# A change to a kernel

A Trainium2 kernel in raw Bass. Each change is traced through the code before it is run; then its result is given, and at the end why.

## The inputs

From the reference program:

~~~python
D_MODEL = 1024
BATCH = 1
SEQ = 256
DEPTH = 1
A_HEADS = 8
A_HEAD_DIM = 128
IDX_HEADS = 8
IDX_DIM = 64
TOPK_MAX = 256
Q_BLOCK = 128
REL_BUCKETS = 32
REL_MAX_DIST = 128
B_HEADS = 8
B_HEAD_DIM = D_MODEL // B_HEADS
B_CHUNK = 64
C_HEADS = 4
C_QK_DIM = 256
C_V_DIM = 512
C_CHUNK = 128
N_GROUPS = 4
EXPERTS_PER_GROUP = 8
N_EXPERTS = N_GROUPS * EXPERTS_PER_GROUP
EXPERT_TOPK = 2
D_EXPERT = 512
EPS = 1e-6
A_WIDTH = A_HEADS * A_HEAD_DIM
B_WIDTH = B_HEADS * B_HEAD_DIM
C_QK_WIDTH = C_HEADS * C_QK_DIM
C_V_WIDTH = C_HEADS * C_V_DIM
IN_SPLITS = (A_WIDTH, A_WIDTH, A_WIDTH, IDX_HEADS * IDX_DIM, IDX_DIM, IDX_HEADS,
             B_WIDTH, B_WIDTH, B_WIDTH, B_WIDTH,
             C_QK_WIDTH, C_QK_WIDTH, C_V_WIDTH, C_V_WIDTH,
             D_MODEL, D_MODEL, D_MODEL)
N_IN = sum(IN_SPLITS)
DEPTH_2 = 2
N_A = DEPTH_2 // 2
N_B = DEPTH_2 - N_A
D_FF = ((8 * D_MODEL // 3 + 127) // 128) * 128
FFN_RES_SCALE = 0.5
D_A = 2 * D_MODEL
CHUNK = 128
SGU_GROUPS = 8
def setup_inputs(seed=0):
    out = dict(first_inputs(seed))
    for name, value in second_inputs(seed + 1).items():
        if name != "x":
            out[name + "_2"] = value
    return out
def setup_inputs(seed=0):
    import zlib
    import numpy as np
    out = dict(_drawn_inputs(seed))
    spreads = {}
    factors = {'norm2_g': 2.765,
     'hgrn_norm_g': 4.145,
     'router_group_b': 64.0,
     'router_expert_b': 8.0,
     'ffn_norm_2': 3.866,
     'mix_norm_2': 3.916,
     'a_ln_g_2': 33.074,
     'a_ln_b_2': 32.238,
     'a_b_s_2': 4.81,
     'kv_norm_2': 20.349,
     'final_norm_2': 8.328}
    for name, (base, spread) in spreads.items():
        noise = np.random.default_rng([zlib.crc32(name.encode()), seed]).standard_normal(out[name].shape)
        drawn = base * np.exp(spread * noise) if base else spread * noise
        out[name] = jnp.asarray(drawn.astype(out[name].dtype))
    for name, factor in factors.items():
        out[name] = (out[name] * factor).astype(out[name].dtype)
    return out
~~~

## The kernel

This version passes the check below. Parts that the changes do not touch are left out, as marked.

~~~python
from contextlib import ExitStack
import numpy as np
import concourse.bass as bass
from concourse import mybir
F32 = mybir.dt.float32
F32R = mybir.dt.float32r
U32 = mybir.dt.uint32
I32 = mybir.dt.int32
ALU = mybir.AluOpType
ACT = mybir.ActivationFunctionType
AX = mybir.AxisListType.X
NR = 5
# ... lines 13 to 16 left out
BIG = 1e30
# ... lines 18 to 41 left out
    def wait_ge(self, *key):
        if key not in self.at:
            assert self.dry, key
            return
        s, v = self.at[key]
        if self.past.get(id(s), 0) < v:
            self.past[id(s)] = v
            self.e.wait_ge(s.sem, v)
# ... lines 50 to 67 left out
        self.succ, self.final, self.raw, self.after = None, None, None, None
# ... lines 69 to 75 left out
        self.end, self.name, self.kind = info.get("end", False), info.get("name"), info.get("kind")
        self.width = info.get("width", 512)
        self.after = None
# ... lines 79 to 86 left out
def rv(ap):
    return ap.bitcast(F32R)
def v256(ap):
    return ap.rearrange("p (c n) -> p c n", n=256)
def build(nc, a, out, scr):
    with ExitStack() as ctx:
        base = (nc.sbuf_base + 31) // 32 * 32
        placed = [0]
        def mem(off, n):
            placed[0] += 1
            return nc.alloc_sbuf_tensor_at(f"m{placed[0]}", [128, n], F32, offset=base + 4 * off)[:, :]
        def hl(offh, offl, n):
            return rv(v256(mem(offh, n))), rv(v256(mem(offl, n)))
# ... lines 100 to 169 left out
        def plan_gemm2(name, W, kc, cols, evenodd=False):
            G[name] = []
            for g, c in enumerate(cols):
                for k0 in range(0, kc, 8):
                    ld = load(lambda r: r[:, 0:2048].rearrange("p (k n) -> p k n", n=256),
                              W[k0 * 128:(k0 + 8) * 128, c:c + 256].rearrange("(k p) n -> p k n", p=128))
                    for b in range(2):
                        v = ld.raw.rearrange("p (k n) -> p k n", n=256)
                        v = v[:, :, b:256:2] if evenodd else v[:, :, 128 * b:128 * b + 128]
                        G[name].append(Piece(plan, ld, v, 1024, name=name, g=g, b=b, k=k0,
                                             end=k0 + 8 == kc and (kc > 8 or b == 1)))
# ... lines 181 to 218 left out
        def plan_first():
            G["first"] = []
            def rows(name, col, half, g, n):
# ... lines 222 to 230 left out
                for i in range(n):
                    G["first"].append(Piece(plan, ld, v[:, :, 256 * i:256 * i + 256], 1024, name=name, g=g + i, k=4 * half,
                                            end=half == 1))
# ... lines 234 to 285 left out
        G["kk"] = [Piece(plan, ld, ld.raw.rearrange("p (k n) -> p k n", n=256)[:, :, 64 * j:64 * j + 64]
                         .unsqueeze(2).to_broadcast([128, 8, 2, 64]), 1024, g=j) for j in range(4)]
# ... lines 288 to 292 left out
        for half in range(2):
# ... lines 294 to 296 left out
            for q in range(2):
                for g in range(2):
                    G["bo"].append(Piece(plan, two[g], two[g].raw[:, 1024 * q:1024 * q + 1024], 1024, name="bo", g=g,
                                         k=4 * half + 2 * q, m=2, end=half == 1 and q == 1))
        plan_ffn(3)
        s, had = 0, [None] * NH
        for p in plan:
            p.before = None
            if p.ada is None:
                p.slot = s % NH
                p.H, p.L = hs[p.slot][:, 0:p.n], ls[p.slot][:, 0:p.n]
# ... lines 308 to 312 left out
        def skey(p, what):
            return (what, p.j)
        eps, cs, cols, g1, g2 = tiny(4), tiny(8), tiny(32), tiny(8), tiny(8)
# ... lines 316 to 329 left out
        n1j, n1D, n1F, n1G = mem(25248, 1024), mem(32288, 256), v256(mem(33312, 2048)), mem(32544, 512)
        hT = hl(27168, 29216, 2048)
# ... lines 332 to 346 left out
        oaT = hl(44592, 46640, 2048)
# ... lines 348 to 350 left out
        obT = hl(24864, 31264, 2048)
        cgs = mem(35872, 512)
        ocT = hl(35360, 39456, 4096)
        mgT = hl(26912, 28960, 2048)
# ... lines 355 to 358 left out
        rF = [v256(mem(o, 1024)) for o in (33312, 46624)]
        rC = mem(51424, 128)
        xs = [rv(mem(o, 2048).rearrange("p (t n) -> p t n", t=2)) for o in (26912, 28960)]
# ... lines 362 to 365 left out
        ST = rv(mem(26912, 2048)).rearrange("p (q n) -> p q n", q=NQ)
# ... lines 367 to 371 left out
        fin = [rv(mem(28960 + 512 * i, 512)) for i in range(4)]
        oX = v256(mem(37408, 2048))
        osg, ohg, oT = [[mem(39456 + 1024 * i + 512 * t, 512) for t in range(2)] for i in range(3)]
        oD, oG, of = mem(21504, 256), mem(21760, 64), osg[0]
        fg = [mem(42528, 1024), mem(43552, 1024)]
        nD, fj = mem(19456, 256), mem(19712, 1024)
        fgain = tiny(8)
        class Norm:
            def __init__(self, name, gain, src, ready, oT=35360, row=None):
# ... lines 381 to 386 stand in the diff
        def halves(what, *head):
            return [[(what, *head, t, q) for t in range(2)] for q in range(2)]
        xt = [x[:, t, :] for t in range(2)]
        nf = [Norm("f0", lambda c: fgain[:, c:c + 1], y, halves("y", NQ - 1), row=21504),
              Norm("f1", gain_of(72), xt, halves("xsg"), row=21760),
              Norm("f2", gain_of(80), xt, halves("xe", 1), row=21504),
              Norm("f3", gain_of(88), xt, halves("xb"), row=21504)]
        nm = [Norm("m0", gain_of(96), xt, halves("xe", 0)),
              Norm("m1", gain_of(104), xt, halves("xe", 2), row=21760)]
        r1 = tiny(2)
        kvT = hl(39456, 41504, 2048)
# ... lines 398 to 404 stand in the diff
        sT = hl(39456, 43552, 4096)
        kk, vv, qq = mem(27936, 1024), mem(28960, 512), mem(29472, 2048)
        gone, SLI = mem(20736, 768), mem(22016, 128)
        osT = hl(39456, 41504, 2048)
        so_ = [43552 + 1536 * i for i in range(6)] + [31904, 33440, 24864, 26400, 35360, 36896]
        sbuf = [[mem(o, 1536) for o in so_[3 * j:3 * j + 3]] for j in range(4)]
# ... lines 411 to 416 left out
        rt = {k: tmp2(4) for k in ("g1", "g2", "Gh")}
# ... lines 418 to 429 left out
        def heads(head):
            gens, h = [], 0
            while h < 8 or gens:
                if h < 8 and len(gens) < 5:
                    gens.append(head(h))
                    h += 1
                for g in list(gens):
                    if next(g, "end") == "end":
# ... lines 438 to 451 left out
        def tensor(e, w):
            ticks = Ticks()
            holder, turn = {}, {"m": 0, "s": 0}
            def take(which, *key):
                if which in turn:
                    i = 4 * (which == "s") + turn[which] % 4
                    turn[which] += 1
                else:
                    i = which
                if i in holder:
                    w.wait_ge("taken", holder[i])
                holder[i] = key
                where_is[key] = i
                return bank[i]
            def full(ins, *key):
                then_inc(ins, f"full{where_is[key]}", ("full", key))
            def used(ins, p, *keys):
                then_inc(ins, "used", skey(p, "used"),
                         *[("full", k) for k in keys])
            def three(o, s, m, first, last, skip=False):
                e.matmul(o, s[0], m[0], start=first, stop=False, skip_group_check=skip)
                e.matmul(o, s[0], m[1], start=False, stop=False, skip_group_check=skip)
                return e.matmul(o, s[1], m[0], start=False, stop=last, skip_group_check=skip)
            def walk(name):
                for p in G[name]:
                    yield p
                    ticks.tick()
            def parts(p, o, n):
                return rv(p.H)[:, o:o + n], rv(p.L)[:, o:o + n]
            def gemm1(name, X, ready, at=None):
                o = {}
                for p in walk(name):
# ... lines 484 to 486 left out
                    w.wait_ge(*skey(p, "L"))
                    for i in range(p.m):
                        k = p.k + i
                        w.wait_ge(*ready(k))
                        for t in range(2):
# ... lines 492 to 494 left out
                            ins = three(o[t][:, 0:p.width], (X[0][:, k, rows], X[1][:, k, rows]),
                                        parts(p, i * p.width, p.width), k == 0, p.end and i == p.m - 1)
                    used(ins, p, *([(name, p.g, t) for t in range(2)] if p.end else []))
            def gemm2(name, X, ready, kc=8, at="m", mid=None):
                o = {}
                for p in walk(name):
                    w.wait_ge(*skey(p, "L"))
                    if p.k == 0:
                        if kc > 8:
                            if p.b == 0:
                                o = {b: take("m", name, p.g, b) for b in range(2)}
                        elif p.b == 0:
                            o[0] = o[1] = take(at, name, p.g)
                    c = 0 if kc > 8 else 256 * p.b
                    for i in range(8):
                        k = p.k + i
                        if mid and i == 4 and p is G[name][0]:
                            mid()
                        w.wait_ge(*ready(k))
# ... lines 514 to 519 stand in the diff
                    v = src[:, i % 2, (c + i // 2) * 128:(c + i // 2 + 1) * 128]
                    o = b[:, 128 * i:128 * i + 128]
                    if D is None:
                        ins = e.transpose(o, v, K(C_ID))
                    else:
                        w.wait_ge(("f2" if key[0] == "kv" else key[0]) + "D", i % 2)
                        ins = e.matmul(o, v, D[:, 128 * (i % 2):128 * (i % 2) + 128], start=True, stop=True)
# ... lines 527 to 532 left out
            def ada(g, q):
                for p in walk(("ada", g, q)):
# ... lines 535 to 552 left out
            def first_ada(g, q):
                for p in walk(("ada", g, q)):
# ... lines 555 to 557 left out
                    for k in range(mine[g, q], 4):
                        for i in range(4):
                            e.matmul(b[:, 128 * i:128 * i + 128], p.view[:, k, 128 * i:128 * i + 128],
                                     cs[:, 4 * q + k:4 * q + k + 1].to_broadcast([128, 128]),
                                     start=q == 0 and k == mine[g, q] and i == 0, stop=False, skip_group_check=True)
            def first_sum(g):
                b = bank[where_is["ada", g]]
                w.wait_ge("ada", g, 1)
                for i in range(4):
                    ins = e.matmul(b[:, 128 * i:128 * i + 128], acc[g][:, 128 * i:128 * i + 128], K(C_ONE), start=False,
                                   stop=True, skip_group_check=True)
                full(ins, "ada", g)
            def first():
                o = {}
                for n, p in enumerate(walk("first")):
                    key = p.name, p.g
                    w.wait_ge(*skey(p, "L"))
                    if p.k == 0:
                        o[key] = take("s" if 4 <= n < 6 else "m", *key)
                    for b in range(2):
                        for i in range(4):
                            k = p.k + i
                            w.wait_ge(*h_ready(k))
                            ins = three(o[key][:, 256 * b:256 * b + 256], parts(p, 256 * i + 128 * b, 128),
                                        (hT[0][:, k, :], hT[1][:, k, :]), k == 0 and b == 0, k == 7, True)
                    used(ins, p, *([key] if p.end else []))
# ... lines 584 to 766 left out
            def w_out():
# ... lines 768 to 779 left out
                for p in walk("wo"):
                    w.wait_ge(*skey(p, "L"))
# ... lines 782 to 843 left out
            def down(q, s, b):
                for i in range(2):
                    c = 2 * (s - 4) + i
                    w.wait_ge("taken", ("et", q))
                    for n in range(2):
                        for j, ld in enumerate(XL["set", q, s]):
                            w.wait_ge(*(("ld", ld.n, i) if (q, s) == (NQ - 1, 5) else ("ld", ld.n)))
                            ins = e.matmul(b[n][32 * j:32 * j + 32, :], eT[q % 2][:, 128 * c + 32 * j:128 * c + 32 * j + 32],
                                           ld.raw[:, 1024 * i + 512 * n:1024 * i + 512 * n + 512], start=c == 0, stop=c == 3,
                                           skip_group_check=True)
# ... lines 854 to 856 left out
            def y_turn():
                for cp in range(4):
                    b = take("m", "f0", cp)
                    for i in range(4):
                        c, t = 2 * cp + i // 2, i % 2
                        w.wait_ge("y", NQ - 2, t, c // 4)
                        e.matmul(b[:, 128 * i:128 * i + 128], y[t][:, 128 * c:128 * c + 128], K(C_ID), start=i == 0, stop=False,
                                 skip_group_check=True)
# ... lines 865 to 917 left out
            def overflow():
# ... lines 919 to 926 left out
                for ex in range(32):
                    for kind in range(2):
                        b = [take(2 * kind + t, "og", ex, kind, t) for t in range(2)]
                        for h in range(2):
# ... lines 931 to 938 left out
                            then_inc(ins, "used", ("ovu", ex, 2 * kind + h), *[("full", ("og", ex, kind, t)) for t in range(2)])
# ... lines 940 to 945 left out
                    for h in range(2):
                        ld = OL[ex, 4 + h]
                        w.wait_ge("ld", ld.n)
                        for i in range(2):
                            c = 2 * h + i
                            for t in range(2):
                                w.wait_ge("taken", ("ot", ex, t))
                                for n in range(2):
                                    ins = e.matmul(acc_[2 * t + n][:, :], oT[t][:, 128 * c:128 * c + 128],
                                                   ld.raw[:, 1024 * i + 512 * n:1024 * i + 512 * n + 512],
                                                   start=ex == 0 and c == 0, stop=ex == 31 and c == 3, skip_group_check=True)
                        then_inc(ins, "used", ("ovu", ex, 4 + h), *([("full", ("oy", i)) for i in range(4)] if ex == 31 else []))
# ... lines 958 to 967 left out
            def row(N, at="s"):
                b = take(at, "row", N.name)
                for t in range(2):
                    w.wait_ge(N.name + "D", t)
                    ins = e.matmul(b[:, 128 * t:128 * t + 128], K(C_ONE), nD[:, 128 * t:128 * t + 128], start=True, stop=True)
                full(ins, "row", N.name)
            def ffn(n, then=None):
                N, fb = nf[n], fbuf[n]
                def outs(c):
                    for p in walk(f"f{n}o{c}"):
                        w.wait_ge(*skey(p, "L"))
                        w.wait_ge("fL", n, c)
# ... lines 980 to 985 left out
                        used(ins, p, *([("fo", n, c)] if p.k == 1 else []))
                def out(c, p, t, q):
                    rows = slice(128 * t, 128 * t + 128)
                    s = fb[2 * (c % 2)][:, p.k, rows], fb[2 * (c % 2) + 1][:, p.k, rows]
                    return three(bank[4 + 2 * t + q][:, :], s, parts(p, 512 * q, 512), c == 0 and p.k == 0,
                                 c == 10 and p.k == 1, True)
                def last_outs():
                    held = list(walk(f"f{n}o10"))
                    for q in range(2):
                        for t in range(2):
                            for p in held:
                                w.wait_ge(*skey(p, "L"))
                                w.wait_ge("fL", n, 10)
                                ins = out(10, p, t, q)
                                if q and t:
                                    used(ins, p, *([("fa", n, 3)] if p.k else []))
# ... lines 1002 to 1005 left out
                def first():
                    held = {z: list(walk(f"f{n}{z}0")) for z in "gu"}
                    o = {}
                    for part in range(2):
                        for z in "gu":
                            for p in held[z]:
                                w.wait_ge(*skey(p, "L"))
                                if part == 0 and p.b == 0:
                                    o[z] = take((4 if z == "g" else 6) if n else "m", p.name, 0)
                                for k in range(4 * part, 4 * part + 4):
                                    w.wait_ge(N.name, k // 2)
                                    ins = three(o[z][:, 256 * p.b:256 * p.b + 256], parts(p, 128 * k, 128),
                                                (N.T[0][:, k, :], N.T[1][:, k, :]), k == 0 and p.b == 0, k == 7, True)
                                if part:
                                    used(ins, p, *([(p.name, 0)] if p.b else []))
                            if part == 0 and z == "g" and n:
                                enter(N, 1)
                            if part == 0 and z == "u" and n == 0:
                                scatter(NQ - 1)
                    if n:
                        row(N, 5)
# ... lines 1027 to 1037 stand in the diff
                        outs(c - 1)
            def mix():
                for _ in range(9):
                    yield
                for n in range(10):
                    if n < 8:
# ... lines 1044 to 1056 left out
            def stick_logits(j):
# ... lines 1058 to 1060 left out
                def block(h, u):
# ... lines 1062 to 1065 left out
                    return e.matmul(b[n // 4][:, 128 * (n % 4):128 * (n % 4) + 128], k_, qq[r, c:c + 128], start=True,
                                    stop=True, skip_group_check=True)
# ... lines 1068 to 1076 left out
            def stick():
                def sums(j, first):
                    b = [take(first + i, "sc", j, i) for i in range(3)]
                    sp = sbuf[j][1]
                    for n in range(12):
                        w.wait_ge("ssp", j, n // 6)
                        o = b[n // 4][:, 128 * (n % 4):128 * (n % 4) + 128]
                        ins = e.matmul(o, SLI, sp[:, 128 * n:128 * n + 128], start=True, stop=n % 3 != 1, skip_group_check=True)
                        if n % 3 == 1:
                            ins = e.matmul(o, K(C_ONE), sp[:, 128 * n + 128:128 * n + 256], start=False, stop=True,
                                           skip_group_check=True)
                        if n % 4 == 3:
                            full(ins, "sc", j, n // 4)
                def values(j):
# ... lines 1091 to 1094 left out
                    for h in range(4):
                        o, c = slice(64 * (h % 2), 64 * (h % 2) + 64), 256 * (h // 2)
                        l_ = sbuf[j][0][:, 384 * PLACE[h]:384 * PLACE[h] + 384]
                        e.matmul(b[o, c:c + 256], v[0], l_[:, 0:256], start=True, stop=False, skip_group_check=True)
                        ins = e.matmul(b[o, c + 128:c + 256], v[1], l_[:, 256:384], start=False, stop=True,
                                       skip_group_check=True)
                    full(ins, "sbo", j)
                for step in range(15):
                    if step == 0:
                        row(nm[1])
# ... lines 1105 to 1110 left out
            def values_in():
                b = take(7, "vv", 0)
                for p in walk("vv"):
                    w.wait_ge(*skey(p, "L"))
                    for i in range(4):
# ... lines 1116 to 1119 left out
                        for t in range(2):
                            rows = slice(128 * t, 128 * t + 128)
                            ins = three(b[:, 256 * t:256 * t + 256], (kvT[0][:, k, rows], kvT[1][:, k, rows]),
                                        parts(p, 256 * i, 256), k == 0 and t == 0, k == 7, True)
                    used(ins, p, *([("vv", 0)] if p.end else []))
            def attention_out():
                o = {}
                for p in walk("bo"):
                    w.wait_ge(*skey(p, "L"))
# ... lines 1129 to 1172 left out
            for p in walk("ik"):
                w.wait_ge(*skey(p, "L"))
# ... lines 1175 to 1178 left out
            for p in walk("iw"):
                w.wait_ge(*skey(p, "L"))
# ... lines 1181 to 1229 left out
            for p in walk("kk"):
                w.wait_ge(*skey(p, "L"))
# ... lines 1232 to 1248 left out
        def scalar(e, w):
            ticks = Ticks()
            split = [0]
            def inc(ins, what, *keys):
                then_inc(ins, "act_" + what, *keys)
            def taken(ins, *key, also=()):
                then_inc(ins, f"bank{where_is[key]}_act", ("taken", key), *also)
            def got(*key):
                w.wait_ge("full", key)
                return bank[where_is[key]]
            def ahead(p):
                ahead_to(reach(p))
            def ahead_to(n):
                while split[0] < n:
                    q = plan[split[0]]
                    split[0] += 1
                    if q.ada is None:
                        w.wait_ge("ld", q.load.n)
                        if q.before:
                            w.wait_ge(*skey(q.before, "used"))
# ... lines 1269 to 1271 left out
            def walk(name):
                for p in G[name]:
                    ahead(p)
                    yield p
                    ticks.tick()
            def run(name, ev=None):
                for p in walk(name):
                    if p.end and ev:
                        ev(p)
            def copier(dst, ntot=None, scale=None, key=None):
                kw = {} if scale is None else {"scale": scale}
                def ev(p):
                    if ntot is None:
                        b = got(p.name, p.g)
                        taken(e.activation(dst[:, 512 * p.g:512 * p.g + 512], b[:, :], ACT.Copy, **kw), p.name, p.g,
                              also=[(p.name, p.g)])
                    else:
                        for t in range(2):
                            b = got(p.name, p.g, t)
                            o = t * ntot + p.g * p.width
                            taken(e.activation(dst[:, o:o + p.width], b[:, 0:p.width], ACT.Copy), p.name, p.g, t,
                                  also=[(p.name, p.g, t), (p.name, t)])
# ... lines 1294 to 1425 left out
            def branch(name):
                for i in range(4):
                    def ev_gate(p):
                        b = got(p.name, p.g)
                        if i:
                            w.wait_ge("bs", name, i - 1)
                        elif name == "A":
                            w.wait_ge("oaL", 1)
                        elif name == "C":
                            w.wait_ge("full", ("ada", 5))
                        taken(e.activation(gs[name], b[:, :], ACT.Sigmoid), p.name, p.g, also=[("bg_s", name, i)])
# ... lines 1437 to 1443 left out
            def mg_high(j):
                w.wait_ge(*skey(G["Cg3"][-1], "used"))
# ... lines 1446 to 1448 left out
            def x_high():
                w.wait_ge(*skey(G["wo"][-1], "used"))
                for i in range(2):
                    w.wait_ge("rrec")
                    inc(e.activation(by8(xs[0], i), x[:, i, :].rearrange("p (c k) -> p k c", k=8), ACT.Copy,
# ... lines 1454 to 1468 left out
            def hidden_high(q):
                for n in range(2):
# ... lines 1471 to 1474 left out
                    inc(e.activation(fin[2 * n], sg if n else hgx, ACT.Copy), "moe", ("finH", q, n))
            def experts():
                for q in range(NQ):
# ... lines 1478 to 1483 left out
                    if q == 0:
                        gather(1)
                        gather(2)
                        for s in range(NQ):
                            b = got("ST", s)
                            taken(e.activation(ST[:, s, :], b[:, 0:256], ACT.Copy), "ST", s)
# ... lines 1490 to 1492 left out
                    taken(e.activation(eT[q % 2], b[:, :], ACT.Copy), "et", q)
# ... lines 1494 to 1496 left out
            def overflow():
# ... lines 1498 to 1501 left out
                for ex in range(32):
# ... lines 1503 to 1507 left out
                    for t in range(2):
# ... lines 1509 to 1511 left out
                        taken(e.activation(oT[t], b[:, :], ACT.Copy), "ot", ex, t)
                w.wait_ge("ov_y")
            def high(N, part, keep=False):
                for T, gain, name in [(N.T, N.gain, N.name)] + ([(kvT, gain_of(112), "kv")] if keep else []):
                    for cp in (2 * part, 2 * part + 1):
# ... lines 1517 to 1519 left out
                        for q in range(2):
                            c = 2 * cp + q
                            inc(e.activation(T[0][:, c, :], b[:, 256 * q:256 * q + 256], ACT.Copy, scale=gain(c)), "turn",
                                (name + "H", cp))
# ... lines 1524 to 1539 left out
            def ffn(n, then=None, keep=False, enters=None):
                N, fb = nf[n], fbuf[n]
                ahead(G[f"f{n}g0"][0])
                (enters or entered)(N, 1, **({"keep": True} if keep else {}))
                def ev_gate(c):
                    w.wait_ge("fg_", n, c)
                    inc(e.activation(fb[4], fb[4], ACT.Silu), "ffn", ("fs", n, c))
                def ev_up(c):
                    w.wait_ge("ff", n, c)
                    if c >= 2:
# ... lines 1550 to 1569 stand in the diff
                        run(f"f{n}o{c - 1}")
                if then:
                    entered(then, 0, keep=n == 1)
                run(f"f{n}o10")
            def ev_z(dst):
                def ev(p):
                    for t in range(2):
                        b = got(p.name, p.g, t)
                        o = 2048 * t + 512 * p.g
                        w.wait_ge("m0rec")
                        taken(e.activation(dst[:, o:o + 512], b[:, :], ACT.Gelu_apprx_tanh, scale=nm[0].ss[:, t:t + 1]), p.name, p.g, t,
                              also=[(p.name, p.g, t)])
                return ev
# ... lines 1583 to 1598 left out
            def stick():
# ... lines 1600 to 1613 left out
                def out_high(j):
                    b = got("sbo", j)
                    inc(e.activation(osT[0].rearrange("p c n -> p (c n)")[:, 512 * j:512 * j + 512], b[:, :], ACT.Copy), "sb",
# ... lines 1617 to 1658 left out
            def h_raw(cp):
                b = got("h", cp)
                taken(e.activation(n1F.rearrange("p c n -> p (c n)")[:, 512 * cp:512 * cp + 512], b[:, :], ACT.Copy), "h", cp,
                      also=[("hr", cp)])
            def h_high(cp):
                w.wait_ge("g1", cp // 2)
                w.wait_ge("hr", cp)
                for c in (2 * cp, 2 * cp + 1):
                    inc(e.activation(hT[0][:, c, :], n1F[:, c, :], ACT.Identity, scale=g1[:, c:c + 1], bias=cols[:, c:c + 1]),
# ... lines 1668 to 1822 left out
        def vector(e, w):
# ... lines 1824 to 1826 left out
            def inc(ins, what, *keys):
                then_inc(ins, "dve_" + what, *keys)
            def taken(ins, *key, also=()):
                then_inc(ins, f"bank{where_is[key]}_dve", ("taken", key), *also)
            def got(*key):
                w.wait_ge("full", key)
                return bank[where_is[key]]
# ... lines 1834 to 1839 left out
            def ahead_to(n):
                while split[0] < n:
# ... lines 1842 to 1846 left out
                    w.wait_ge(*skey(q, "H"))
                    if q.before:
                        w.wait_ge(*skey(q.before, "used"))
# ... lines 1850 to 1866 left out
            def walk(name):
                for p in G[name]:
                    ahead(p)
                    yield p
                    ticks.tick()
            def run(name, ev=None):
                for p in walk(name):
                    if p.end and ev:
                        ev(p)
# ... lines 1876 to 1909 left out
            def turned_low(name, T, cp, gain=None):
                b = got(name, cp)
                w.wait_ge(name + "H", cp)
                if gain is None:
                    H, L = [z.rearrange("p c n -> p (c n)")[:, 512 * cp:512 * cp + 512] for z in T]
# ... lines 1915 to 1922 left out
            def split_low(name, T, src):
                for i in range(2):
                    w.wait_ge(name + "H", i)
                    H, L = [z.rearrange("p c n -> p (c n)")[:, 1024 * i:1024 * i + 1024] for z in T]
# ... lines 1927 to 2043 left out
            def ev_rot(dst):
                def ev(p):
                    b = got(p.name, p.g)
                    d = dst[:, 512 * p.g:512 * p.g + 512]
                    w.wait_ge("full", ("hgo", 1, 1))
                    e.tensor_tensor(d.rearrange("p (e n) -> p e n", e=2), b[:, :].rearrange("p (e n) -> p e n", e=2),
                                    K(C_COS, 256).unsqueeze(1).to_broadcast([128, 2, 256]), ALU.mult)
                    if p.g or p.name == "ck":
                        w.wait_ge("rotG", p.name if p.g else "cq", (p.g - 1) % 4)
                    taken(e.tensor_tensor(rot, b[:, :], K(C_SIN, 512), ALU.mult), p.name, p.g, also=[("rot", p.name, p.g)])
# ... lines 2054 to 2102 left out
            def mg_low(j):
                w.wait_ge("mgH", j)
                o = slice(512 * j, 512 * j + 512)
                H, L = [z.rearrange("p c n -> p (c n)")[:, o] for z in mgT]
# ... lines 2107 to 2170 left out
                    ins = e.scalar_tensor_tensor(out=R["g1"][:, t, :], in0=gl[:, t, :], scalar=R["m"][:, t:t + 1], in1=io,
                                                 op0=ALU.is_equal, op1=ALU.mult)
# ... lines 2173 to 2198 left out
                inc(e.tensor_tensor(R["g1"], gl, bc(R["m"], 4), ALU.subtract), "route", ("gexp0",))
# ... lines 2200 to 2308 left out
            def low(N, part, keep=False):
                kinds = [(N.T, N.gain, N.name)] + ([(kvT, gain_of(112), "kv")] if keep else [])
                for T, gain, name in kinds:
                    for cp in (2 * part, 2 * part + 1):
                        b = got(N.name, cp)
                        w.wait_ge(name + "H", cp)
                        for q in range(2):
                            c = 2 * cp + q
                            ins = e.scalar_tensor_tensor(out=T[1][:, c, :], in0=b[:, 256 * q:256 * q + 256], scalar=gain(c),
                                                         in1=T[0][:, c, :].bitcast(F32), op0=ALU.mult, op1=ALU.subtract)
# ... lines 2319 to 2332 left out
            def entered(N, part, keep=False):
                low(N, part, keep)
                if part:
# ... lines 2336 to 2338 left out
                    if N.row:
                        factor_out(N)
            def row(N):
                b = got("row", N.name)
                taken(e.tensor_copy(N.row, b[:, 0:256]), "row", N.name, also=[(N.name + "row",)])
                w.wait_ge(N.name + "row")
            def ffn(n, then_=None, keep=False, enters=None):
# ... lines 2346 to 2369 stand in the diff
                            run(f"f{n}g0")
                            run(f"f{n}u0")
                            if n == 0:
                                f0_x()
                        elif c == 1:
# ... lines 2375 to 2385 stand in the diff
                        run(f"f{n}o{c - 1}")
                for q in range(2):
                    for t in range(2):
                        if q and t and then_:
                            entered(then_, 0, keep=n == 1)
                        b = got("fa", n, 2 * t + q)
# ... lines 2392 to 2435 left out
            def ev_add(key):
                def ev(p):
                    for t in range(2):
                        b = got(p.name, p.g, t)
                        o = x[:, t, 512 * p.g:512 * p.g + 512]
                        taken(e.tensor_tensor(o, o, b[:, :], ALU.add), p.name, p.g, t, also=[(key, t, p.g)])
                return ev
            def stick():
# ... lines 2444 to 2464 left out
                def out_low(j):
                    b = got("sbo", j)
                    w.wait_ge("osH", j)
                    H, L = [z.rearrange("p c n -> p (c n)")[:, 512 * j:512 * j + 512] for z in osT]
                    taken(e.tensor_tensor(L, b[:, :], H.bitcast(F32), ALU.subtract), "sbo", j, also=[("osT", j)])
                for step in range(16):
                    if step == 0:
                        row(nm[1])
# ... lines 2473 to 2497 left out
            def h_whole(cp):
                w.wait_ge("g1", cp // 2)
# ... lines 2500 to 2506 left out
            def h_low(cp):
                w.wait_ge("hG", cp)
                w.wait_ge("hH", cp)
                H, L = [z.rearrange("p c n -> p (c n)")[:, 512 * cp:512 * cp + 512] for z in hT]
# ... lines 2511 to 2668 left out
            def ev_q(i):
                def ev(p):
                    b = got(p.name, 0)
                    taken(e.scalar_tensor_tensor(out=v256(qq[:, 512 * i:512 * i + 512]), in0=v256(b[:, :]), scalar=0.125,
                                                 in1=nm[1].row.unsqueeze(1).to_broadcast([128, 2, 256]), op0=ALU.mult,
                                                 op1=ALU.mult), p.name, 0, also=[("qq", i)])
# ... lines 2675 to 2687 left out
        def gpsimd(e, w):
            ticks = Ticks()
            def inc(ins, what, *keys):
                then_inc(ins, "pool_" + what, *keys)
            def run(name, ev=None):
                for p in G[name]:
                    if p.end and ev:
                        ev(p)
                    ticks.tick()
# ... lines 2697 to 2748 left out
            def ev_rot(dst):
                def ev(p):
                    d = dst[:, 512 * p.g:512 * p.g + 512]
                    w.wait_ge("rot", p.name, p.g)
                    e.tensor_tensor(d[:, 0:256], d[:, 0:256], rot[:, 256:512], ALU.add)
                    inc(e.tensor_tensor(d[:, 256:512], d[:, 256:512], rot[:, 0:256], ALU.add), "rot",
                        ("rotG", p.name, p.g), (p.name, p.g))
# ... lines 2756 to 2802 left out
        def sync(e, w):
            split = [0]
            fetched = set()
            def fetch(ld):
                if ld.prev:
                    w.wait_ge(*(ld.prev.release or skey(ld.prev.final, "L")))
# ... lines 2809 to 2816 left out
            def run(*names):
                for name in names:
                    for p in G[name]:
                        ahead(p)
            def first(kind, n):
                return next(ld for ld in loads if ld.slot == (kind, n))
            def branch(name):
                for i in range(4):
# ... lines 2825 to 2827 left out
                    if g in (4, 10) and q:
                        kind = g // 2
                        if kind == 2:
                            w.wait_ge(*skey(G["Aw3"][-1], "used"))
# ... lines 2832 to 2835 left out
                    if name == "C":
                        w.wait_ge("full", ("ocT", 7))
                        w.wait_ge(*skey(G["Bw3"][-1], "used"))
# ... lines 2839 to 2875 left out
            w.wait_ge(*skey(G["Cw3"][-1], "used"))
# ... lines 2877 to 2879 left out
            w.wait_ge(*skey(G["wo"][-1], "used"))
# ... lines 2881 to 2941 left out
def constants():
    p, j = np.arange(128)[:, None], np.arange(128)[None, :]
    f = lambda z: np.broadcast_to(z, (128, 128)).astype(np.float32)
    parts = [f(p == j), f(1.0), f(p + j == 127), f(p < j), f(p > j), f(p <= j), f(j), f(np.where(j <= p, 0.0, -BIG))]
# ... lines 2946 to 2958 left out
    return np.ascontiguousarray(np.concatenate(parts, axis=1).astype(np.float32))
# ... lines 2960 to 2986 left out
~~~

## The check

Each version is built for the chip and then run in the instruction-level simulator with its race detector on. The run must end, and the outputs must be finite and agree with the reference within bounds. A version can fail by a data race, a semaphore race, a deadlock, NaN or inf, wrong values, a read of memory that it has not written, or a refusal by the build. The simulator fills memory that was never written with NaN and refuses most reads of bytes that still belong to an earlier tile.

## Change 1, to the kernel above

~~~diff
--- before.py
+++ after.py
@@ -381,6 +381,7 @@
                 self.name, self.gain, self.src, self.ready = name, gain, src, ready
                 self.sq, self.ss, self.half = tiny(4), tiny(2), tiny(2)
                 self.T = hl(oT, oT + 2048, 2048)
+                self.both = rv(mem(oT, 4096).rearrange("p (h c n) -> p c h n", h=2, c=8))
                 self.row = row is not None and mem(row, 256)
         def gain_of(o):
             return lambda c: VT[:, o + c:o + c + 1]
@@ -398,7 +399,7 @@
         fbuf = []
         for n in range(4):
             o = 24864 if n else 39456
-            fbuf.append([rv(v256(mem(o + 512 * i, 512))) for i in range(4)] + [mem(o + 2048, 512), mem(o + 2560, 512)])
+            fbuf.append([rv(v256(mem(o + 512 * i, 512))) for i in range(4)] + [mem(o + 2048, 512), mem(o + 2560, 512), mem(o + 3072, 512)])
         zu, zv = mem(24864, 4096), mem(28960, 4096)
         wsr, ws = mem(43552, 1024), mem(47664, 1024)
         lng, lnb = mem(48688, 2048), mem(50736, 2048)
@@ -514,6 +515,17 @@
                         ins = three(o[p.b][:, c:c + 256], parts(p, 128 * i, 128), (X[0][:, k, :], X[1][:, k, :]),
                                     k == 0, k == kc - 1)
                     used(ins, p, *([(name, p.g, p.b) if kc > 8 else (name, p.g)] if p.end else []))
+            def gemm2_wide(name, N):
+                for p in walk(name):
+                    w.wait_ge(*skey(p, "L"))
+                    b = take("m", name, p.b)
+                    for k in range(8):
+                        w.wait_ge(N.name, k // 2)
+                        H, L = parts(p, 128 * k, 128)
+                        e.matmul(b[:, :].rearrange("p (h n) -> p h n", h=2), H, N.both[:, k], start=k == 0, stop=False,
+                                 skip_group_check=True)
+                        ins = e.matmul(b[:, 0:256], L, N.T[0][:, k, :], start=False, stop=k == 7, skip_group_check=True)
+                    used(ins, p, (name, p.b))
             def turn_pair(key, src, c, D=None):
                 b = take("s", *key)
                 for i in range(4):
@@ -1027,11 +1039,13 @@
                 for c in range(12):
                     if c == 0:
                         first()
+                    elif n == 0 and c == 1:
+                        gemm2("f0g1", N.T, lambda k: (N.name, k // 2))
+                        row(N)
+                        gemm2("f0u1", N.T, lambda k: (N.name, k // 2))
                     elif c < 11:
-                        gemm2(f"f{n}g{c}", N.T, lambda k: (N.name, k // 2))
-                        if n == 0 and c == 1:
-                            row(N)
-                        gemm2(f"f{n}u{c}", N.T, lambda k: (N.name, k // 2))
+                        gemm2_wide(f"f{n}g{c}", N)
+                        gemm2_wide(f"f{n}u{c}", N)
                     if c == 11:
                         last_outs()
                     elif c:
@@ -1550,20 +1564,33 @@
                         w.wait_ge("full", ("fo", n, c - 2))
                     inc(e.activation(fb[2 * (c % 2)].rearrange("p c n -> p (c n)"), fb[5], ACT.Copy), "ffn",
                         ("fH", n, c))
+                def run_copied(z, c, ev=None):
+                    for p in walk(f"f{n}{z}{c}"):
+                        if c > (n == 0):
+                            b = p.b
+                            k = got(p.name, b)
+                            if z == "u":
+                                w.wait_ge("fga", n, c, b)
+                            elif c - 1 > (n == 0):
+                                w.wait_ge("fua", n, c - 1, b)
+                            inc(e.activation(fb[6][:, 256 * b:256 * b + 256], k[:, 256:512], ACT.Copy), "ffn",
+                                (f"f{z}c", n, c, b))
+                        if p.end and ev:
+                            ev(c)
                 for c in range(12):
                     if c < 11:
                         if c == 0:
                             run(f"f{n}g0")
                             run(f"f{n}u0")
                         elif c == 1:
-                            run(f"f{n}g1")
+                            run_copied("g", 1)
                             ev_gate(0)
                             ev_up(0)
                             ev_gate(1)
-                            run(f"f{n}u1", lambda p: ev_up(1))
+                            run_copied("u", 1, ev_up)
                         else:
-                            run(f"f{n}g{c}", lambda p: ev_gate(c))
-                            run(f"f{n}u{c}", lambda p: ev_up(c))
+                            run_copied("g", c, ev_gate)
+                            run_copied("u", c, ev_up)
                     if c == 11:
                         ahead(G[f"f{n}o10"][0])
                     elif c:
@@ -2346,24 +2373,53 @@
                 N, fb = nf[n], fbuf[n]
                 ahead(G[f"f{n}g0"][0])
                 (enters or entered)(N, 1, **({"keep": True} if keep else {}))
+                def wide(c):
+                    return c > (n == 0)
+                def halves_added(z, c, b):
+                    k = got(f"f{n}{z}{c}", b)
+                    if z == "g":
+                        w.wait_ge("ff", n, c - 1)
+                    else:
+                        w.wait_ge("fL", n, c - 1)
+                    o = fb[4 if z == "g" else 5][:, 256 * b:256 * b + 256]
+                    w.wait_ge(f"f{z}c", n, c, b)
+                    taken(e.tensor_tensor(o, k[:, 0:256], fb[6][:, 256 * b:256 * b + 256], ALU.add), f"f{n}{z}{c}", b,
+                          also=[(f"f{z}a", n, c, b)])
                 def ev_gate(c):
                     if c == 0:
                         row(N)
+                    factors = N.row.unsqueeze(1).to_broadcast([128, 2, 256])
+                    if wide(c):
+                        halves_added("g", c, 1)
+                        w.wait_ge("fga", n, c, 1)
+                        inc(e.tensor_tensor(v256(fb[4]), v256(fb[4]), factors, ALU.mult), "ffn", ("fg_", n, c))
+                        return
                     b = got(f"f{n}g{c}", 0)
                     if c:
                         w.wait_ge("ff", n, c - 1)
-                    taken(e.tensor_tensor(v256(fb[4]), v256(b[:, :]), N.row.unsqueeze(1).to_broadcast([128, 2, 256]),
-                                          ALU.mult), f"f{n}g{c}", 0, also=[("fg_", n, c)])
+                    taken(e.tensor_tensor(v256(fb[4]), v256(b[:, :]), factors, ALU.mult), f"f{n}g{c}", 0, also=[("fg_", n, c)])
                 def ev_up(c):
-                    b = got(f"f{n}u{c}", 0)
-                    w.wait_ge("fs", n, c)
-                    if c:
-                        w.wait_ge("fL", n, c - 1)
-                    taken(e.tensor_tensor(fb[5], fb[4], b[:, :], ALU.mult), f"f{n}u{c}", 0, also=[("ff", n, c)])
+                    if wide(c):
+                        halves_added("u", c, 1)
+                        w.wait_ge("fua", n, c, 1)
+                        w.wait_ge("fs", n, c)
+                        inc(e.tensor_tensor(fb[5], fb[4], fb[5], ALU.mult), "ffn", ("ff", n, c))
+                    else:
+                        b = got(f"f{n}u{c}", 0)
+                        w.wait_ge("fs", n, c)
+                        if c:
+                            w.wait_ge("fL", n, c - 1)
+                        taken(e.tensor_tensor(fb[5], fb[4], b[:, :], ALU.mult), f"f{n}u{c}", 0, also=[("ff", n, c)])
                     w.wait_ge("ff", n, c)
                     w.wait_ge("fH", n, c)
                     H, L = [z.rearrange("p c n -> p (c n)") for z in fb[2 * (c % 2):2 * (c % 2) + 2]]
                     inc(e.tensor_tensor(L, fb[5], H.bitcast(F32), ALU.subtract), "ffn", ("fL", n, c))
+                def run_added(z, c, ev):
+                    for p in walk(f"f{n}{z}{c}"):
+                        if p.end:
+                            ev(c)
+                        elif wide(c):
+                            halves_added(z, c, 0)
                 for c in range(12):
                     if c < 11:
                         if c == 0:
@@ -2375,11 +2431,13 @@
                             run(f"f{n}g1")
                             ev_gate(0)
                             ev_up(0)
+                            if wide(1):
+                                halves_added("g", 1, 0)
                             ev_gate(1)
-                            run(f"f{n}u1", lambda p: ev_up(1))
+                            run_added("u", 1, ev_up)
                         else:
-                            run(f"f{n}g{c}", lambda p: ev_gate(c))
-                            run(f"f{n}u{c}", lambda p: ev_up(c))
+                            run_added("g", c, ev_gate)
+                            run_added("u", c, ev_up)
                     if c == 11:
                         ahead(G[f"f{n}o10"][0])
                     elif c:
~~~

### Trace

1. Hunks in order.
- `Norm`: adds `both`, a float32r view `p c h n` of a new `mem(oT, 4096)` over the bytes of `T[0]` and `T[1]`.
- `fbuf`: adds `fb[6] = mem(o + 3072, 512)`.
- TensorE `gemm2_wide`: one "m" bank per piece, two matmuls per k, key `(name, p.b)`.
- TensorE `ffn`: wide for every c from 1 to 10, except n = 0, c = 1.
- ScalarE `run_copied`: copies `k[:, 256:512]` to `fb[6]`, waits `fga`/`fua`, increments `fgc`/`fuc`.
- ScalarE loop: calls `run_copied`.
- VectorE `halves_added`, new `ev_gate`, `ev_up`, `run_added`: write `fb[4]`, `fb[5]`, signal `taken`, `fga`, `fua`.
- VectorE loop: calls them, plus `halves_added("g", 1, 0)`.

2. Arithmetic. Element `h*2048 + c*256 + n` of `both` is `T[h][:, c, n]`, so `both[:, k]` is [128, 2, 256]. Bank columns 0:256 get H·XH, columns 256:512 get H·XL, and the second matmul adds L·XH onto 0:256. The output is 512 fp32, one bank. `start=k == 0` covers all 512 columns, so every bit is set again before anything accumulates. The old `three` computed H·XH + H·XL + L·XH; the sum of the halves gives the same three terms. Half b lands in columns 256b, as `c = 256 * p.b` did.

3. Who writes the bytes read under `N.both`? ScalarE `high` writes `T[0]`, VectorE `low` writes `T[1]`, both under the older names, as float32r. Each `mem` call makes a new tensor `m{placed}`; nothing ever writes under this one. On the chip the bytes are the same, and `w.wait_ge(N.name, k // 2)` orders them exactly as the old `ready(k)` did. The simulator refuses most reads of bytes that still belong to an earlier tile. Whether a tensor placed by `alloc_sbuf_tensor_at` counts as a separate owner is not settled by the printed lines, and the Trainium skill does not say. Every printed aliasing (`zu` over `fbuf`, `sT` over `kvT`) is reuse of space, written and read under one name. This read is the first printed one across names, so it stays an open risk, first met at `f0g2`, k = 0.

4. Placement of `fb[6]`. For n ≥ 1 it spans 27936 to 28448, the start of `kk` (27936 to 28960) and inside `zu` and `xs[0]`. For n = 0 it spans 42528 to 43040, the first half of `fg[0]`, and inside `kvT[1]` (41504 to 43552). Is `kk` live across an FFN? `keep=n == 1` fills `kvT` at the end of FFN 1 or the entry of FFN 2; if the `kk` projection ran before FFN 2, `fb[6]` would overwrite keys. The old `fb[5]` ended at 27936, exactly where `kk` starts, and for n = 0 at 42528, exactly where `fg[0]` starts, which looks like packing for joint life. The lines that write and read `kk` and `fg` are left out, so no verdict rests here.

5. Banks and turn order. The "m" banks are 0 to 3. In FFN n ≥ 1, `first` uses 4 and 6 and `row` uses 5; each wide c then takes four "m" banks: g b0, g b1, u b0, u b1. The next c reuses each behind `w.wait_ge("taken", holder[i])`. `taken` comes from the VectorE add, which follows `fgc`/`fuc`, so the ScalarE read is finished as well. For n = 0, g0, u0, g1, u1 use four turns and c = 2 reuses them behind their old `taken`. `full` for `(name, p.b)` rides on the last matmul through `used`, and matmuls complete in program order.

6. PSUM collision between the two readers of one bank? The Trainium skill, PSUM — Partial Sum Buffer, states that ScalarE and VectorE reading one bank together collide even on disjoint columns. `w.wait_ge(f"f{z}c", n, c, b)` stands before the add, so the copy has completed. The add has one PSUM input and one SBUF input, which is legal.

7. `fb[6]` reuse, n = 1. Half b: copy g(1), add g(1), copy u(1) behind `fga`, add u(1), copy g(2) behind `fua` of c − 1, since 2 − 1 > 0. At c = 10 the same pair holds. For n = 0 the first copy is g(2); 1 > 1 is false, and no `fua` exists for c = 1, so skipping is right. Across FFNs 1, 2, 3 the first copy follows the ScalarE `ev_up(10)` of the previous FFN, which waited `ff`, itself after both `fua` adds (`fua` 1 was waited, and half 0 completes earlier on the same semaphore-carrying stream only if queue order holds; the u b0 add is two waits back, with `ff` at c = 10 reading its output).

8. `fb[4]` and `fb[5]`. The g add waits `ff` (c − 1), the last reader of `fb[4]`. The u add waits `fL` (c − 1), which itself followed `fH` (c − 1), so both readers of `fb[5]` are done. The scale by `factors` waits only `fga` for b = 1, and the product only `fua` for b = 1, while both read half 0 too. Half 0 was written by an earlier VectorE instruction, on a different bank semaphore. The Trainium skill, VectorE: DVE Perf Modes, says one intervening DVE op removes the stale read; here the b = 1 add intervenes and its completion is waited, on a strict FIFO queue. That covers half 0.

9. Deadlock at c = 1, n ≥ 1? ScalarE: `run_copied("g", 1)` needs full of g1 b0 and b1, before `ev_gate(0)`. TensorE issues g1 after `row(N, 5)`; its takes wait on banks of the earlier phase and on the `L` splits, which VectorE does before its own `ev_gate(0)`. Then TensorE u1 takes two further banks, no wait on g1. VectorE: `ev_gate(0)`, `ev_up(0)`, add g b0, add g b1, `fg_`; ScalarE Silu, copy u b0 (`fga` met), copy u b1, `ev_up`. No cycle here.

10. Deadlock through lookahead? `ahead(p)` splits later pieces and waits `used` of `q.before`, the piece NH slots earlier. In `run_added`, `ahead(g b1)` now precedes the g b1 add, and TensorE's u pieces of c need `taken` from c − 1 only, already given. g(c + 1) needs `taken` of g(c), given before VectorE walks u(c). A cycle needs `reach` to wait on a piece at least four ahead; `reach` and NH are left out, and the old loop had similar depth.

11. Weighing. The printed waits close the bank, `fb[4]`, `fb[5]` and `fb[6]` hazards, and the values are unchanged. Open: the read through `both` under a name never written (step 3), which would be met first and on every schedule if ownership goes by name; then `fb[6]` over `kk` and `fg[0]` (step 4). Neither is shown to fail by the printed lines. The riskiest new access is `N.both[:, k]`, ordered by `w.wait_ge(N.name, k // 2)`. The forecast is a pass, held with low confidence.

Verdict before the run: it passes the check (chance of passing: 50 in 100).

### Result

The version read memory that it had not written, or went out of bounds.

~~~text
RuntimeError: Attempt to read data for sbuf tensor m164_212 (id: 169) accessed memory that's potentially conflicting with
  - m162_210 (line 97, 
~~~

## Trying a fix

Step 3 names this fault. `mem` numbers tensors by call: in one `Norm`, `hl` makes `m162_210` for `T[0]`, then the tensor of `T[1]`, and `both` makes `m164_212`. Line 97 is the `alloc_sbuf_tensor_at` line; the message is cut there. One tensor must back all three views.

~~~diff
--- before.py
+++ after.py
@@ -381,6 +381,7 @@
                 self.name, self.gain, self.src, self.ready = name, gain, src, ready
                 self.sq, self.ss, self.half = tiny(4), tiny(2), tiny(2)
-                self.T = hl(oT, oT + 2048, 2048)
-                self.both = rv(mem(oT, 4096).rearrange("p (h c n) -> p c h n", h=2, c=8))
+                pair = mem(oT, 4096)
+                self.T = rv(v256(pair[:, 0:2048])), rv(v256(pair[:, 2048:4096]))
+                self.both = rv(pair.rearrange("p (h c n) -> p c h n", h=2, c=8))
                 self.row = row is not None and mem(row, 256)
         def gain_of(o):
~~~

The writes through `T[0]` and `T[1]` and the read through `both` now name one tensor, at unchanged addresses and in unchanged order, and no space is added. The printed waits already order the accesses. What remains is the fault that this one may have hidden: `fb[6]` over `kk` or `fg[0]`, whose lifetimes rest on left-out lines. Both are likely dead while `fb[6]` is in use, so a pass is more likely than not. Chance of passing: 72 in 100.

The patched version passed the check.

The run confirms that one shared tensor ends the refusal, and it reports no conflict over `fb[6]`. The patch only quiets the check: addresses, instructions and waits are as before (not run on a chip), nothing is given up, and no order is added. "Both are likely dead" was a guess at left-out lines; the run shows no clash but does not give the lifetimes of `kk` and `fg[0]`.

## Why change 1 failed

The rule comes from the check and the message: the simulator tracks ownership per allocated tensor, whatever address two tensors share, and refuses most reads through one of bytes that belong to another. Before the change, the printed lines read a `Norm`'s output through `N.T`, the names that wrote it. By the code only the checker objects: the bytes are identical and `w.wait_ge(N.name, k // 2)` orders the read as `ready(k)` did (not run on a chip).

The trace in hindsight. Step 3 located the read, quoted the rule and noted "nothing ever writes under this one", then backed off: "Whether a tensor placed by `alloc_sbuf_tensor_at` counts as a separate owner is not settled by the printed lines". The printed `mem` gives every call a fresh name, `f"m{placed[0]}"`, the check refuses most reads of bytes owned by an earlier tile, and step 3 had found no other printed read across names. Those three facts made a refusal the better forecast.

Step 11 then called the access "ordered by `w.wait_ge(N.name, k // 2)`", which settles timing and not ownership. It forecast a pass although it had ranked this fault first and, "if ownership goes by name", met on every schedule.

The second suspicion, step 4's `fb[6]` over `kk` and `fg[0]`, has correct offsets; the patched version keeps that placement, and its run did not report it.

To carry over. When a change adds a view over SBUF placed by hand, check whether the view is sliced from the tensor that the writers use or comes from a new allocation call. In most cases a read of bytes that another tensor's writes own, such as one through a new name that is never written, fails the simulator's ownership check, however well semaphores order the read.
